# A change to a kernel

A Trainium2 kernel in raw Bass. Each change is traced through the code before it is run; then its result is given, and at the end why.

## The inputs

From the reference program:

~~~python
D_MODEL = 1024
BATCH = 1
SEQ = 512
DEPTH = 2
N_A = DEPTH // 2
N_B = DEPTH - N_A
H_A = 4
DK_A = D_MODEL // H_A
DV_A = 2 * DK_A
WIDTH_A = H_A * DV_A
CHUNK = 128
ROPE_BASE_A = 10000.0
H_B = 16
QK_NOPE = 128
QK_ROPE = 64
V_HEAD = 128
Q_LORA = 768
KV_LORA = 512
WIDTH_B = H_B * V_HEAD
Q_BLOCK = 128
ROPE_BASE_B = 10000.0
IN_A = H_A * DK_A * 2 + WIDTH_A + WIDTH_A
IN_B = Q_LORA + WIDTH_B
DEEPNORM_ALPHA = (2.0 * DEPTH) ** 0.25
DEEPNORM_BETA = (8.0 * DEPTH) ** -0.25
DEPTH_2 = 1
MIX_WIDTH = D_MODEL
POOL_WIDTH = MIX_WIDTH // 2
POOL_WINDOWS = (2, 4, 8, 16)
N_POOL_GROUPS = len(POOL_WINDOWS)
POOL_GROUP = POOL_WIDTH // N_POOL_GROUPS
NA_WIDTH = MIX_WIDTH - POOL_WIDTH
NA_HEAD_DIM = 64
NA_HEADS = NA_WIDTH // NA_HEAD_DIM
GRID_W = 64
WIN_ROWS = 8
WIN_COLS = 16
COL_BLOCK = 16
COL_BAND = 2 * WIN_COLS
N_COL_BLOCKS = GRID_W // COL_BLOCK
D_FF = 4 * D_MODEL
IN_WIDTH = POOL_WIDTH + 3 * NA_WIDTH
EPS = 1e-6
_drawn_inputs = setup_inputs
def setup_inputs(seed=0):
    out = dict(first_inputs(seed))
    for name, value in second_inputs(seed + 1).items():
        if name != "x":
            out[name + "_2"] = value
    return out
def setup_inputs(seed=0):
    import zlib
    import numpy as np
    out = dict(_drawn_inputs(seed))
    spreads = {}
    factors = {'b_q_norm': 8.0,
     'kv_norm': 8.0,
     'norm_mix_g_2': 4.723,
     'norm_mlp_g_2': 3.364,
     'final_g_2': 2.868}
    for name, (base, spread) in spreads.items():
        noise = np.random.default_rng([zlib.crc32(name.encode()), seed]).standard_normal(out[name].shape)
        drawn = base * np.exp(spread * noise) if base else spread * noise
        out[name] = __import__('jax').numpy.asarray(drawn.astype(out[name].dtype))
    for name, factor in factors.items():
        out[name] = (out[name] * factor).astype(out[name].dtype)
    return out
~~~

## The kernel

This version passes the check below. Parts that the changes do not touch are left out, as marked.

~~~python
from contextlib import ExitStack
import numpy as np
import concourse.bass as bass
from concourse import mybir
F32 = mybir.dt.float32
F32R = mybir.dt.float32r
BF16 = mybir.dt.bfloat16
ALU = mybir.AluOpType
ACT = mybir.ActivationFunctionType
AX = mybir.AxisListType.X
P = 128
SEQ = 512
DM = 1024
TT = SEQ // P
KX = DM // P
# ... lines 16 to 19 left out
HA, DKA, DVA = 4, 256, 512
# ... lines 21 to 23 left out
KQ, KC = QLORA // P, KVLORA // P
# ... lines 25 to 38 left out
PAD = 8
PANEL = 2304
PAN = 2048
# ... lines 42 to 45 left out
BO = M0 + 3 * PAIRS
L0 = BO + 8
WO = L0 + 8
UP = WO + 4
# ... lines 50 to 52 left out
COL_CG, COL_QG, COL_PS = 0, KC, KC + KQ
COLS = COL_PS + 4
# ... lines 55 to 59 left out
class Own:
    def __init__(self, eng, sem):
        self.eng, self.sem, self.n, self.i, self.per = eng, sem, 0, 0, 0
    def mark(self, ins):
        ins.then_inc(self.sem, 1)
        self.n += 1
# ... lines 66 to 72 left out
def program(nc, t, out):
    with ExitStack() as ctx:
        def sb(name, shape, dt=F32, where=ctx):
            return where.enter_context(nc.sbuf_tensor(name, shape, dt))
        def gap(name, lines, where=ctx):
            if lines:
                sb(name, [P, 16 * lines], F32, where)
        def sem(name):
            return ctx.enter_context(nc.semaphore(name))
        bank = [ctx.enter_context(nc.psum_tensor(f"bank{i}", [P, 512], F32)) for i in range(8)]
# ... lines 83 to 90 stand in the diff
        grow = sb("grow", [P, DM])
        ident = sb("ident", [P, P])
        cols = sb("cols", [P, COLS])
# ... lines 94 to 97 left out
        first_layer = ctx.enter_context(ExitStack())
        oT = sb("oT", [P, HA * VT, SEQ], F32, first_layer)
        with ExitStack() as h:
# ... lines 101 to 110 left out
        with ExitStack() as h:
# ... lines 112 to 114 left out
            rows = sb("rows", [P, 2, DM], F32, h)
# ... lines 116 to 147 left out
        with ExitStack() as h:
            bT = sb("bT", [P, HB, SEQ], F32, h)
            gap("gap_br", 1, h)
            br_hi = sb("br_hi", [P, 4, SEQ], F32R, h)
            br_lo = sb("br_lo", [P, 4, SEQ], F32R, h)
            rows2 = sb("rows2", [P, 2, DM], F32, h)
        with ExitStack() as h:
# ... lines 155 to 162 stand in the diff
            with ExitStack() as f:
                nv_hi = sb("nv_hi", [P, 2, 2 * NBLK, P], F32R, f)
                nv_lo = sb("nv_lo", [P, 2, 2 * NBLK, P], F32R, f)
                gap("gap_nz", 1, f)
# ... lines 167 to 173 stand in the diff
                    npt_lo = sb("npt_lo", [P, 2, SEQ], F32R, g)
                gap("gap_upad", 136, f)
                with ExitStack() as g:
# ... lines 177 to 188 stand in the diff
                cr_hi = sb("cr_hi", [P, 4, SEQ], F32R, f)
                cr_lo = sb("cr_lo", [P, 4, SEQ], F32R, f)
        with ExitStack() as h:
            hid = sb("hid", [P, KF, SEQ], F32, h)
            gap("gap_dr", 1, h)
# ... lines 194 to 196 left out
        landed = [sem(f"landed{i}") for i in range(2)]
        first = [sem(f"first{c}") for c in range(3)]
        zeros = sem("zeros")
        w_hi = sem("w_hi")
# ... lines 201 to 203 left out
        half_done = sem("half_done")
        aux = {n: sem(f"ld_{n}") for n in ("x", "const", "decay", "kr", "rows", "rows2", "ropeb", "bias",
# ... lines 206 to 216 left out
        ar_h = sem("ar_h")
        ar_l = sem("ar_l")
# ... lines 219 to 291 left out
        l_w = sem("l_w")
        l_wl = sem("l_wl")
        l_v = sem("l_v")
        l_vt = sem("l_vt")
        l_u = sem("l_u")
        l_up = sem("l_up")
        l_q = sem("l_q")
        l_qhi = sem("l_qhi")
        l_qlo = sem("l_qlo")
        l_pool = sem("l_pool")
        l_phi = sem("l_phi")
        l_plo = sem("l_plo")
        l_mix = sem("l_mix")
        l_mo = sem("l_mo")
        l_bhi = sem("l_bhi")
        l_blo = sem("l_blo")
        e_s = sem("e_s")
        e_nb = sem("e_nb")
        e_exp = sem("e_exp")
# ... lines 311 to 314 left out
        e_tlo = sem("e_tlo")
        e_o = sem("e_o")
        e_oc = sem("e_oc")
# ... lines 318 to 320 left out
        o_st = sem("o_st")
        z_g = sem("z_g")
# ... lines 323 to 330 stand in the diff
            if p in APART:
                return whi_a, wlo_a
            i = (p + sum(p > b for b in APART)) % 2
            return whi[i], wlo[i]
        def split_dots(pe, dst, a_hi, a_lo, b_hi, b_lo, start, stop):
            pe.matmul(dst, a_hi, b_hi, start=start, stop=False)
            pe.matmul(dst, a_hi, b_lo, start=False, stop=False)
            return pe.matmul(dst, a_lo, b_hi, start=False, stop=stop)
        block = ctx.enter_context(nc.Block())
        @block.sync
        def _(sp):
            def load(p, width=PAN, n=0):
                if p >= 2:
                    sp.wait_ge(w_lo, 2 * n + 2 * (p - 1))
                sp.dma_start(stage[p % 2][:, 0:width],
                             t["w"][bass.ds(n + p, 1), :, 0:width].rearrange("a p n -> (a p) n")
                             ).then_inc(landed[p % 2], 16)
            for c in range(4):
                r = slice(c * 512, (c + 1) * 512)
                sp.dma_start(stage[0][:, r], t["w"][0, :, r]).then_inc(first[c] if c < 3 else landed[0], 16)
# ... lines 351 to 353 left out
            sp.dma_start(cols[:, :], t["cols"]).then_inc(aux["const"], 16)
# ... lines 355 to 383 left out
            with sp.Fori(0, (L0 + 2 - BO) // 2) as i:
                for j in range(2):
                    load(BO + 3 + j, PAN, 2 * i)
            load(L0 + 5)
            def band(hp):
                b = hp % 2
                if hp >= 2:
                    sp.wait_ge(l_blo, hp - 1)
                grid = t["v_spill"].rearrange("(r c) n -> r c n", c=GRID)
                for j in range(NBLK):
                    for half in range(2):
                        sp.dma_start(nv[:, b, 2 * j + half, :],
                                     grid[4 * half:4 * half + 4, BAND_START[j]:BAND_START[j] + BAND,
                                          hp * P:(hp + 1) * P]).then_inc(vld[b], 16)
# ... lines 398 to 409 stand in the diff
            for q in range(TT - 1):
                sp.wait_ge(r_h, 2 * TT + q + 1)
                sp.dma_start(out[q * P:(q + 1) * P, :], xres[:, q, :]).then_inc(o_st, 16)
            sp.wait_ge(r_h, 3 * TT)
            sp.dma_start(out[SEQ - P:SEQ, 512:DM], xres[:, TT - 1, 512:DM]).then_inc(o_st, 16)
            sp.wait_ge(o_st, 16 * (TT + 1))
        @block.gpsimd
        def _(pool):
            def split_lo(p, width=PAN, n=0):
                for s in range(2):
                    pool.wait_ge(w_hi, 2 * n + (2 * p + s + 1))
                    r = slice(s * width // 2, (s + 1) * width // 2)
                    hi, lo = parts(p)
                    pool.tensor_tensor(lo[:, r], stage[p % 2][:, r], hi[:, r].bitcast(F32), ALU.subtract
                                       ).then_inc(w_lo, 1)
# ... lines 425 to 434 left out
            for kk in range(4):
                pool.wait_ge(ar_h, kk + 1)
                if kk == 3:
                    pool.wait_ge(a_o, 4 * HA)
                pool.tensor_tensor(ar_lo[:, kk, :], oT[:, kk, :], ar_hi[:, kk, :].bitcast(F32), ALU.subtract
                                   ).then_inc(ar_l, 1)
            split_lo(AO + 1)
            with pool.Fori(0, (B0 - AO - 2) // 2) as i:
                for j in range(2):
                    split_lo(AO + 2 + j, PAN, 2 * i)
            for p in range(B0, M0):
                split_lo(p)
            with pool.Fori(0, PAIRS // 2) as i:
                for j in range(6):
                    split_lo(M0 + j, PANEL if j % 3 == 0 else PAN, 6 * i)
# ... lines 450 to 456 stand in the diff
                pool.wait_ge(w_hi, 2 * p + s // 2 + 1)
                last = pool.tensor_tensor(lo[:, r], stage[p % 2][:, r], hi[:, r].bitcast(F32), ALU.subtract)
                if s % 2:
                    last.then_inc(w_lo, 1)
# ... lines 461 to 467 left out
            band_lo(0)
            for m in range(NS):
# ... lines 470 to 484 stand in the diff
                for j in range(2):
                    split_lo(UP + 1 + j, PAN, 2 * i)
            split_lo(PANELS - 1)
        @block.tensor
        def _(pe):
            def panel(p, nk):
                return [w[:, 0:PANEL // nk * nk if nk == KQ else PAN].rearrange("p (k n) -> p k n", k=nk)
                        for w in parts(p)]
            def need(p, n, nk, k):
                if k in (0, nk // 2):
                    pe.wait_ge(w_lo, 2 * n + (2 * p + 1 + (k > 0)))
            def tiles(p, n, nk, parts, moving, lo, hi, before, signal):
                wh, wl = panel(p, nk)
                for m in range(lo, hi):
                    before(m)
                    for k in range(nk):
                        if m == lo:
                            need(p, n, nk, k)
                        c = slice(m * P, (m + 1) * P)
                        last = split_dots(pe, parts[m][:, :], wh[:, k, c], wl[:, k, c],
                                          moving[0][:, k, :], moving[1][:, k, :], k == 0, k == nk - 1)
                    last.then_inc(signal, 1)
            def token_tiles(p, n, nk, k0, dst, start, stop, before, signal):
                wh, wl = panel(p, nk)
                for q in range(TT):
# ... lines 510 to 516 left out
                    if stop:
                        last.then_inc(signal, 1)
                if not stop:
                    last.then_inc(half_done, 1)
            def nothing(_):
# ... lines 522 to 529 left out
            def first_product(src, ready, count, round_, p, signal, turned):
# ... lines 531 to 545 left out
                half(1, 0).then_inc(signal, 1)
# ... lines 547 to 549 left out
                half(1, 1).then_inc(signal, 1)
# ... lines 551 to 555 left out
                half(0, 3).then_inc(half_done, 1)
                half(1, 2, 2, 4).then_inc(signal, 1)
                half(1, 3).then_inc(signal, 1)
            def project_out(p0, nk, hi, lo, a0, free=None, turn=None, order=range(TT)):
                def half(n, j, first):
                    wh, wl = panel(p0 + j, 2)
                    for b in range(2):
                        kk = 2 * j + b
                        need(p0 + j, n, 2, b)
                        pe.wait_ge(ar_l, 2 * n + (a0 + kk + 1))
# ... lines 566 to 573 left out
                    last.then_inc(half_done, 1)
# ... lines 575 to 579 left out
                for q, j in LAST:
# ... lines 581 to 584 left out
                    for kk, c in ((0, 0), (0, 1), (1, 0), (1, 1)) if q == 0 else ((0, 0), (1, 0), (0, 1), (1, 1)):
                        if q == 0 and c == 0:
                            need(p, 0, 2, kk)
                            pe.wait_ge(ar_l, a0 + nk - 3 + 2 * j + kk)
# ... lines 589 to 594 left out
                    if (q, j) == (3, 0):
                        last.then_inc(half_done, 1)
            A, B, E, O = bank[0:4], bank[4:8], bank[0::2], bank[1::2]
# ... lines 598 to 600 left out
            def rest(h, n):
# ... lines 602 to 611 left out
                tiles(A0 + 4, n, KX, A, (xhi, xlo), 0, 2, lambda m: pe.wait_ge(a_vlo, 4 * h + (m + 1)), a_g)
# ... lines 613 to 645 left out
            with pe.Fori(1, HA) as h:
                n = 6 * h
                tiles(A0, n, KX, B, (xhi, xlo), 0, 2, lambda m: pe.wait_ge(a_ot, 4 * h + (m + 1)), a_qk)
                tiles(A0 + 1, n, KX, B[2:], (xhi, xlo), 0, 2, lambda m: pe.wait_ge(a_ot, 4 * h + (m + 3)),
# ... lines 650 to 680 left out
            with pe.Fori(0, PAIRS // 2) as it:
                for s in range(2):
# ... lines 683 to 713 left out
                    def turn(e, i):
# ... lines 715 to 719 left out
                        src = q * (q + 1) // 2 * P + kt * P
# ... lines 721 to 769 left out
            first_product(h_tok, r_h, 0, 2, L0, l_v, 1)
# ... lines 771 to 796 stand in the diff
                q, c = b // 2, b % 2
                r, w = slice(q * P, (q + 1) * P), slice(c * 512, c * 512 + 512)
# ... lines 799 to 818 stand in the diff
                    pe.wait_ge(l_qlo, 4 * hp + 4)
                    pe.wait_ge(l_dup, 4 * hp + 4)
                for e in range(2):
# ... lines 822 to 825 left out
                    pe.matmul(o, z[:, 0, e, j * P:(j + 1) * P], keys[0], start=True, stop=False)
# ... lines 827 to 836 stand in the diff
                        a = (2 * e + half) * P
                        last = pe.transpose(bank[6 + m % 2][:, a:a + P], nt[:, m % 3, e, half * P:(half + 1) * P],
                                            ident[:, :])
                last.then_inc(e_t, 1)
# ... lines 841 to 847 stand in the diff
                    pe.wait_ge(l_blo, hp + 1)
                pe.wait_ge(e_tlo, m + 1)
                for half in range(2):
                    p_ = [x[:, m % 2, :].rearrange("p (e a n) -> p e a n", e=2, a=2)[:, :, half, :]
                          for x in (npt_hi, npt_lo)]
                    last = split_dots(pe, bank[3 - m % 2][:, 0:256],
                                      nv_hi[:, hp % 2, 2 * j + half, :], nv_lo[:, hp % 2, 2 * j + half, :],
# ... lines 855 to 902 stand in the diff
                if q == 3:
                    turn_x(h2_tok, r_h, TT, j)
                for kk, c in ((0, 0), (0, 1), (1, 0), (1, 1)) if q == 0 else ((0, 0), (1, 0), (0, 1), (1, 1)):
                    if q == 0 and c == 0:
                        need(WO + 2 + j, 0, 2, kk)
                        pe.wait_ge(ar_l, A0_WO + KX - 3 + 2 * j + kk)
                    last = mixed(4 + 2 * j + kk, 2 * q + c)
                    if j == 1 and kk == 1:
                        last.then_inc(y_done, 1)
                if (q, j) == (3, 0):
                    last.then_inc(half_done, 1)
            for s in range(2):
                pe.wait_ge(xt_lo, 3 * KX + 4 * (s + 1))
                r = slice(256 * s, 256 * s + 256)
# ... lines 917 to 937 left out
        def _(act):
            def split_hi(p, used=None, count=0, width=PAN, n=0):
                act.wait_ge(landed[p % 2], 8 * n + 16 * (p // 2 + 1))
                if used is not None:
                    act.wait_ge(used, count)
                for s in range(2):
                    r = slice(s * width // 2, (s + 1) * width // 2)
                    act.activation(parts(p)[0][:, r], stage[p % 2][:, r], ACT.Copy).then_inc(w_hi, 1)
            def copy(dst, src, signal, scale=1.0):
                act.activation(dst, src, ACT.Copy, scale=scale).then_inc(signal, 1)
# ... lines 948 to 1020 left out
            for c in range(4):
                r = slice(c * 512, (c + 1) * 512)
                act.wait_ge(first[c] if c < 3 else landed[0], 16)
# ... lines 1024 to 1028 left out
            act.sem_inc(w_hi, 2)
            act.wait_ge(xt_lo, KX)
            act.dma_start(xres[:, :, :], t["x"]).then_inc(aux["x"], 16)
            A, B, E, O = bank[0:4], bank[4:8], bank[0::2], bank[1::2]
# ... lines 1033 to 1069 left out
            def outputs(k):
                if k == HA * VT - 4:
                    act.wait_ge(a_ot, 4 * HA + 4)
                elif k == 4:
                    act.dma_start(rows[:, :, :], t["ln"][0]).then_inc(aux["rows"], 16)
                    split_hi(AO + 1, a_g, 4 * HA + 4)
            project_out(AO, HA * VT, oT, ar_hi, HA, outputs)
            norms(0, ln=0, scratch=gate[:, :, :].rearrange("p (t a) n -> p t (a n)", a=2), round_=1, next_panel=B0,
                  done=HA + 7)
# ... lines 1079 to 1172 left out
            def outputs_b(k):
                if k == 4:
                    split_hi(BO + 1, m_g, 2 * PAIRS + 2)
# ... lines 1176 to 1182 left out
            norms(TT, ln=1, rms=0, squares_to=h_tok, scratch=mixT[:, 0:4, :].rearrange("p (t a) n -> p t (a n)", a=2),
                  round_=2, next_panel=L0, done=HA + 16)
            act.wait_ge(r_h, TT)
            act.dma_start(grow[:, :], t["grow"][1]).then_inc(aux["grow"], 16)
            act.dma_start(wp[:, :, :], t["wp"]).then_inc(aux["wp"], 16)
# ... lines 1188 to 1197 stand in the diff
            def static(b):
                act.wait_ge(aux["static"], 16)
                for e in range(2):
                    other = slice(DHN * (1 - e), DHN * (1 - e) + DHN)
                    for a in range(2):
                        copy(nz[b][other, 1 + 2 * a, e, :], mixT[other, a, :], l_mk)
            def band_hi(hp):
                b = hp % 2
                act.wait_ge(vld[b], 128 * (hp // 2 + 1))
                if hp >= 2:
                    act.wait_ge(e_o, 4 * (hp - 1))
# ... lines 1209 to 1215 stand in the diff
                    act.wait_ge(l_mix, g)
                copy(pool_hi[:, :], win[:, 0, 0:SEQ], l_phi)
# ... lines 1218 to 1224 stand in the diff
                for e in range(2):
                    f = slice(DHN * e, DHN * e + DHN)
                    copy(by_block(z[f, 0, e, :]), from_rows(bank[0][f, :]), l_qhi)
            def keys(hp):
                z = nz[hp % 2]
                act.wait_ge(l_q, 2 * hp + 2)
                for e in range(2):
# ... lines 1232 to 1263 stand in the diff
                    act.wait_ge(e_nb, 2 * (i + 1))
                    if i >= 3:
                        act.wait_ge(e_t, i - 2)
                    for e in range(2):
                        act.activation(nt[:, i % 3, e, :], bank[4 + i % 2][:, e * 256:(e + 1) * 256], ACT.Exp,
                                       scale=-1.0, bias=nsm[:, i % 3, 0, e:e + 1],
                                       accum_out=nsm[:, i % 3, 1, e:e + 1]).then_inc(e_exp, 1)
                if 2 <= i < NS + 2:
                    m = i - 2
                    act.wait_ge(e_t, m + 1)
                    if m >= 2:
                        act.wait_ge(e_o, m - 1)
# ... lines 1276 to 1287 stand in the diff
                    queries(3)
                if i == 10:
# ... lines 1290 to 1309 stand in the diff
                    act.wait_ge(e_o, m + 1)
                    for e in range(2):
# ... lines 1312 to 1317 stand in the diff
            norms(2 * TT, rms=1, squares_to=h2_tok, round_=3, next_panel=UP, done=HA + 20)
            act.wait_ge(r_h, 2 * TT)
            act.dma_start(grow[:, :], t["grow"][2]).then_inc(aux["grow"], 16)
            def hidden(m, i):
# ... lines 1322 to 1324 left out
                if m % 2:
                    split_hi(UP + 2 + m // 2, u_m, 4 * i + (m + 1), PAN, 2 * i)
# ... lines 1327 to 1359 left out
        def _(dve):
            own = Own(dve, dv)
            def lo_of(dst, src, hi, signal):
                dve.tensor_tensor(dst, src, hi.bitcast(F32), ALU.subtract).then_inc(signal, 1)
            def lo_scaled(dst, src, scale, hi, signal):
                dve.scalar_tensor_tensor(out=dst, in0=src, scalar=scale, in1=hi.bitcast(F32), op0=ALU.mult,
                                         op1=ALU.subtract).then_inc(signal, 1)
            def first_tiles(src, hi, lo, a0, k0=0, count=4):
                for kk in range(k0, k0 + count):
                    dve.wait_ge(ar_h, a0 + kk + 1)
                    lo_of(lo[:, kk, :], src[:, kk, :], hi[:, kk, :], ar_l)
            def project_out(nk, src, hi, lo, a0):
                with dve.Fori(1, nk // 4) as i:
                    for kk in range(4):
                        dve.wait_ge(ar_h, 4 * i + (a0 + kk + 1))
# ... lines 1375 to 1485 left out
            A, B, E, O = bank[0:4], bank[4:8], bank[0::2], bank[1::2]
# ... lines 1487 to 1553 left out
            dve.wait_ge(aux["rows"], 16)
# ... lines 1555 to 1564 left out
            def rotate(src, signal):
# ... lines 1566 to 1571 left out
                dve.tensor_tensor(rtmp[:, 0, :], rtmp[:, 0, :], rtmp[:, 1, :], ALU.add).then_inc(signal, 1)
# ... lines 1573 to 1598 left out
            def pairs(it, last=False):
                for s in range(2):
# ... lines 1601 to 1643 left out
                    def gated(e, src):
                        dve.wait_ge(m_o, c(2, e + 1))
                        dve.wait_ge(m_gt, c(2, e + 3))
                        dve.tensor_tensor(gt[:, e, :], src[:, :], gt[:, e, :], ALU.mult).then_inc(m_og, 1)
# ... lines 1648 to 1667 left out
            dve.wait_ge(aux["rows2"], 16)
            dve.wait_ge(aux["grow"], 16)
# ... lines 1670 to 1677 stand in the diff
            def pooled(g, first=0, last=4):
                if first == 0:
                    dve.wait_ge(l_up, g + 1)
                    if g:
                        dve.wait_ge(l_plo, g)
                for level in range(g + 1):
# ... lines 1684 to 1690 stand in the diff
                                                   src[:, lo + ahead:hi + ahead], ALU.add))
# ... lines 1692 to 1698 stand in the diff
                dve.scalar_tensor_tensor(out=win[:, 0, 0:SEQ], in0=dst[:, PAD:PAD + SEQ], scalar=1.0 / WINDOWS[g],
                                         in1=u, op0=ALU.mult, op1=ALU.subtract).then_inc(l_pool, 1)
            def pooled_lo(g):
                dve.wait_ge(l_phi, g + 1)
                lo_of(pool_lo[:, :], win[:, 0, 0:SEQ], pool_hi[:, :], l_plo)
            def queries(hp):
                z = nz[hp % 2]
                for e in range(2):
                    f, other = (slice(DHN * x, DHN * x + DHN) for x in (e, 1 - e))
                    dve.wait_ge(l_qhi, 4 * hp + e + 1)
                    lo_of(by_block(z[other, 0, e, :]), from_rows(bank[0][f, :]), by_block(z[f, 0, e, :]), l_qlo)
                    dve.tensor_copy(z[f, 1, e, :], z[f, 0, e, :].bitcast(F32)).then_inc(l_dup, 1)
            def keys(hp):
                z = nz[hp % 2]
                for e in range(2):
                    f, other = (slice(DHN * x, DHN * x + DHN) for x in (e, 1 - e))
                    dve.wait_ge(l_qhi, 4 * hp + e + 3)
                    lo_scaled(z[f, 3, e, :], bank[1][f, :], SCALE_N, z[f, 2, e, :], l_qlo)
                    dve.tensor_copy(z[other, 2, e, :], z[f, 2, e, :].bitcast(F32)).then_inc(l_dup, 1)
            def normalise(m):
                dve.wait_ge(e_exp, 2 * m + 2)
# ... lines 1720 to 1724 left out
            def turned(m):
                dve.wait_ge(e_thi, m + 1)
                if m >= 2:
                    dve.wait_ge(e_o, m - 1)
# ... lines 1729 to 1752 stand in the diff
                    at = BAND_START[j] - BLK * j + 16
                    dve.wait_ge(e_s, i + 1)
                    if i >= 3:
                        dve.wait_ge(e_exp, 2 * (i - 2))
# ... lines 1757 to 1761 left out
                if 1 <= i <= NS:
# ... lines 1763 to 1767 left out
                if i == 4:
                    queries(2)
                if i == 6:
                    keys(2)
                if i == 8:
# ... lines 1773 to 1786 stand in the diff
                dve.wait_ge(u_r, 4 * i + (m + 5))
# ... lines 1788 to 1799 left out
            def gather(q, c):
                w = slice(c * 512, (c + 1) * 512)
# ... lines 1802 to 1817 left out
            dve.tensor_scalar(small[:, 0, 0:1], small[:, 3, 0:1], 1.0 / DM, RMS_EPS, ALU.mult, ALU.add).then_inc(z_g, 1)
            gather(q, 1).then_inc(n_x, 1)
            dve.wait_ge(n_x, 4 * TT + 1)
            dve.tensor_tensor(hid[:, 9, :], xres[:, q, 512:DM], grow[:, 512:DM], ALU.mult).then_inc(z_g, 1)
# ... lines 1822 to 1824 left out
            dve.tensor_scalar(xres[:, q, 512:DM], hid[:, 9, :], small[:, 2, 0:1], None, ALU.mult).then_inc(r_h, 1)
def panels(w, nk, width):
    k, n = w.shape
    x = w.reshape(k // (nk * P), nk, P, n // width, width).transpose(3, 0, 2, 1, 4)
    return x.reshape(-1, P, nk * width)
def kernel(**inputs):
# ... lines 1831 to 1833 left out
    a_in, b_in, n_in = f["a_w_in"][0], f["b_w_in"][0], f["w_in_2"][0]
    groups = []
    for h in range(HA):
# ... lines 1837 to 1839 left out
        groups += [panels(q, KX, 256), panels(k, KX, 256), panels(v, 4, 512), panels(g, KX, 256)]
    groups += [panels(f["a_w_out"][0], 2, DM)]
    groups += [panels(f["kv_w_down"][:, :KVLORA], 4, 512), panels(b_in[:, :512], 4, 512),
               panels(b_in[:, 512:QLORA], KX, 256)]
    uq = f["b_w_uq"][0].reshape(QLORA, HB, NOPE + ROPE)
    up = f["kv_w_up"].reshape(KVLORA, HB, NOPE + VH)
    for n in range(PAIRS):
        a, b = 2 * n, 2 * n + 1
        groups += [panels(np.concatenate([uq[:, a, :NOPE], uq[:, b, :NOPE], uq[:, a, NOPE:], uq[:, b, NOPE:]], 1),
                          KQ, 384),
                   panels(np.concatenate([up[:, a, :NOPE], up[:, b, :NOPE], up[:, a, NOPE:], up[:, b, NOPE:]], 1),
# ... lines 1851 to 1860 stand in the diff
        w[at:at + len(g), :, :g.shape[2]] = g
        at += len(g)
    assert at == PANELS
    def column(v):
        return v.reshape(-1, P).T
    x = f["x"].reshape(SEQ, DM)
    a = {"w": w, "x": x.reshape(TT, P, DM).transpose(1, 0, 2), "xT": x.T.reshape(KX, P, SEQ).transpose(1, 0, 2)}
    a["cols"] = np.concatenate([column(f["kv_norm"]), column(f["b_q_norm"][0]), column(f["pool_scale_2"][0])], 1)
    a["ln"] = np.broadcast_to(np.stack([f["ln_g"], f["ln_b"]], 1)[:, None], (2, P, 2, DM))
    a["grow"] = np.broadcast_to(np.stack([f["norm_mix_g_2"][0], f["norm_mlp_g_2"][0], f["final_g_2"]])[:, None],
                                (3, P, DM))
    kr = f["kv_w_down"][:, KVLORA:]
    a["wkr"] = np.concatenate([kr, kr], 1).reshape(KX, P, P).transpose(1, 0, 2)
    a["wp"] = f["w_pool_2"][0].transpose(1, 0, 2)
# ... lines 1875 to 1918 left out
~~~

## The check

Each version is built for the chip and then run in the instruction-level simulator with its race detector on. The run must end, and the outputs must be finite and agree with the reference within bounds. A version can fail by a data race, a semaphore race, a deadlock, NaN or inf, wrong values, a read of memory that it has not written, or a refusal by the build. The simulator fills memory that was never written with NaN and refuses most reads of bytes that still belong to an earlier tile.

## Change 1, to the kernel above

~~~diff
--- before.py
+++ after.py
@@ -83,8 +83,16 @@
         stage = [sb(f"stage{i}", [P, PANEL]) for i in range(2)]
         whi = [sb(f"whi{i}", [P, PANEL], F32R) for i in range(2)]
         wlo = [sb(f"wlo{i}", [P, PANEL], F32R) for i in range(2)]
-        whi_a = sb("whi_a", [P, PAN], F32R)
-        wlo_a = sb("wlo_a", [P, PAN], F32R)
+        with ExitStack() as h:
+            whi_a = sb("whi_a", [P, PAN], F32R, h)
+            wlo_a = sb("wlo_a", [P, PAN], F32R, h)
+        with ExitStack() as h:
+            wp_hi = sb("wp_hi", [P, 4, P], F32R, h)
+            wp_lo = sb("wp_lo", [P, 4, P], F32R, h)
+            pool_hi = sb("pool_hi", [P, SEQ], F32R, h)
+            win = sb("win", [P, 2, SEQ + 2 * PAD], F32, h)
+            upad_b = sb("upad_b", [P, 2, SEQ + 2 * PAD], F32, h)
+        gap("gap_a", 256)
         xhi = sb("xhi", [P, KX, SEQ], F32R)
         xlo = sb("xlo", [P, KX, SEQ], F32R)
         xres = sb("xres", [P, TT, DM])
@@ -155,8 +163,6 @@
             mixT = sb("mixT", [P, 4, SEQ], F32, h)
             with ExitStack() as f:
                 wp = sb("wp", [P, 4, P], F32, f)
-                wp_hi = sb("wp_hi", [P, 4, P], F32R, f)
-                wp_lo = sb("wp_lo", [P, 4, P], F32R, f)
             mixN = sb("mixN", [P, 4, SEQ], F32, h)
             with ExitStack() as f:
                 h_tok = sb("h_tok", [P, TT, DM], F32, f)
@@ -167,7 +173,8 @@
                 nz = [sb(f"nz{i}", [P, 4, 2, SEQ], F32R, f) for i in range(2)]
                 bias = sb("bias", [P, HN, ROWS, BIAS_W], F32, f)
                 with ExitStack() as g:
-                    upad = sb("upad", [P, 4, SEQ + 2 * PAD], F32, g)
+                    upad_a = sb("upad_a", [P, 2, SEQ + 2 * PAD], F32, g)
+                    gap("gap_edge", 66, g)
                     edge = sb("edge", [P, 4, 2 * PAD], F32, g)
                 with ExitStack() as g:
                     npt_hi = sb("npt_hi", [P, 2, SEQ], F32R, g)
@@ -177,12 +184,9 @@
                     v_tok = sb("v_tok", [P, TT, SEQ], F32, g)
                 nv = sb("nv", [P, 2, 2 * NBLK, P], F32, f)
                 with ExitStack() as g:
-                    win = sb("win", [P, 2, SEQ + 2 * PAD], F32, g)
-                    pool_hi = sb("pool_hi", [P, SEQ], F32R, g)
-                    pool_lo = sb("pool_lo", [P, SEQ], F32R, g)
-                with ExitStack() as g:
                     nt = sb("nt", [P, 3, 2, 256], F32, g)
                     nsm = sb("nsm", [P, 3, 3, 2], F32, g)
+                    pool_lo = sb("pool_lo", [P, SEQ], F32R, g)
             with ExitStack() as f:
                 h2_tok = sb("h2_tok", [P, TT, DM], F32, f)
                 gap("gap_cr", 1, f)
@@ -323,8 +327,11 @@
         z_out = sem("z_out")
         steps = [(hp, j) for hp in range(HN // 2) for j in range(NBLK)]
         NS = len(steps)
+        upad = [upad_a[:, 0, :], upad_a[:, 1, :], upad_b[:, 0, :], upad_b[:, 1, :]]
         def by_block(x):
             return x.rearrange("p (j r c) -> p j r c", j=NBLK, r=ROWS)
+        mixed_in = [mixT[:, 0, :], mixT[:, 1, :], mixN[:, 0, :], mixN[:, 1, :],
+                    mixN[:, 2, :], mixN[:, 3, :], mixT[:, 2, :], mixT[:, 3, :]]
         def from_rows(x):
             return x.rearrange("p (r j c) -> p j r c", j=NBLK, r=ROWS)
         def parts(p):
@@ -398,12 +405,12 @@
             sp.wait_ge(vst, 16)
             band(0)
             band(1)
-            for p in range(L0 + 6, WO + 2):
+            load(L0 + 6)
+            load(L0 + 7)
+            band(2)
+            band(3)
+            for p in range(WO, UP):
                 load(p)
-            band(2)
-            load(WO + 2)
-            band(3)
-            load(WO + 3)
             with sp.Fori(0, (PANELS - UP) // 2) as i:
                 for j in range(2):
                     load(UP + j, PAN, 2 * i)
@@ -450,7 +457,7 @@
             with pool.Fori(0, (L0 - BO) // 2) as i:
                 for j in range(2):
                     split_lo(BO + j, PAN, 2 * i)
-            for p in range(L0, L0 + 7):
+            for p in range(L0, L0 + 6):
                 split_lo(p)
             def quarter(p, s):
                 (hi, lo), r = parts(p), slice(s * PAN // 4, (s + 1) * PAN // 4)
@@ -470,15 +477,16 @@
                 if m == 0:
                     band_lo(1)
                 if m in (2, 3):
-                    quarter(L0 + 7, 2 * (m - 2))
-                    quarter(L0 + 7, 2 * (m - 2) + 1)
+                    quarter(L0 + 6, 2 * (m - 2))
+                    quarter(L0 + 6, 2 * (m - 2) + 1)
                 if m in (6, 7):
-                    quarter(WO, 2 * (m - 6))
-                    quarter(WO, 2 * (m - 6) + 1)
+                    quarter(L0 + 7, 2 * (m - 6))
+                    quarter(L0 + 7, 2 * (m - 6) + 1)
                 if m in (7, 11):
                     band_lo(m // 4 + 1)
                 if m >= 12:
-                    quarter(WO + 1, m - 12)
+                    quarter(WO, m - 12)
+            split_lo(WO + 1)
             for p in range(WO + 2, UP + 1):
                 split_lo(p)
             with pool.Fori(0, (PANELS - UP - 2) // 2) as i:
@@ -771,26 +779,38 @@
             def mix(g):
                 pe.wait_ge(l_wl, 1)
                 pe.wait_ge(l_plo, g + 1)
-                pe.wait_ge((l_vt, l_up, l_mo, l_mo)[g], (2, 2, 1, 2)[g])
-                split_dots(pe, bank[2 + g % 2][:, :], wp_hi[:, g, :], wp_lo[:, g, :], pool_hi[:, :], pool_lo[:, :],
+                if g < 3:
+                    pe.wait_ge((l_vt, l_up, l_up)[g], (2, 2, 3)[g])
+                else:
+                    pe.wait_ge(e_oc, 2 * NS)
+                split_dots(pe, bank[(2, 3, 0, 2)[g]][:, :], wp_hi[:, g, :], wp_lo[:, g, :], pool_hi[:, :], pool_lo[:, :],
                            True, True).then_inc(l_mix, 1)
-            def qk(hp, m, i):
-                p, k = L0 + 4 + hp, i // 3
+            def feature(p, m, i, signal):
+                k = i // 3
                 wh, wl = panel(p, KX)
-                if i == 0:
-                    if hp:
-                        pe.wait_ge(l_qlo, 4 * (hp - 1) + 2 * (m + 1))
-                    else:
-                        pe.wait_ge((l_vt, l_up)[m], 1)
                 if m == 0 and i % 3 == 0:
                     need(p, 0, KX, k)
                 left, right = ((wh, xhi), (wh, xlo), (wl, xhi))[i % 3]
                 last = pe.matmul(bank[m][:, :], left[:, k, m * P:(m + 1) * P], right[:, k, :], start=i == 0,
                                  stop=i == 23)
                 if i == 23:
-                    last.then_inc(l_q, 1)
+                    last.then_inc(signal, 1)
+            def qk(hp, m, i):
+                if i == 0:
+                    if hp:
+                        pe.wait_ge(l_qlo, 4 * (hp - 1) + 2 * (m + 1))
+                    else:
+                        pe.wait_ge((l_vt, l_up)[m], 1)
+                feature(L0 + 3 + hp, m, i, l_q)
+            def u_late(m, i):
+                if i == 0:
+                    pe.wait_ge(l_qlo, (14, 16)[m])
+                feature(L0 + 7, m, i, l_u)
             def fill(g):
-                qk(1 + g // 48, g % 48 // 24, g % 24)
+                if g < 144:
+                    qk(1 + g // 48, g % 48 // 24, g % 24)
+                else:
+                    u_late((g - 144) // 24, g % 24)
             A0_WO = HA * VT + HB
             def mixed(kk, b):
                 wh, wl = panel(WO + kk // 2, 2)
@@ -799,20 +819,19 @@
                 hi, lo = (xhi, xlo) if kk < 4 else (cr_hi, cr_lo)
                 return split_dots(pe, bank[b][:, :], hi[:, kk % 4, r], lo[:, kk % 4, r], wh[:, kk % 2, w],
                                   wl[:, kk % 2, w], kk == 0, kk == KX - 1)
-            def early(v):
-                kk, b = v // 2, v % 2
-                if b == 0:
-                    need(WO + kk // 2, 0, 2, kk % 2)
-                    pe.wait_ge(ar_l, A0_WO + kk + 1)
-                if kk == 0:
-                    pe.wait_ge(l_qlo, (14, 16)[b])
-                mixed(kk, b)
+            def early(b):
+                pe.wait_ge((l_mo, l_up)[b], (3, 4)[b])
+                for kk in range(2):
+                    if b == 0:
+                        need(WO, 0, 2, kk)
+                        pe.wait_ge(ar_l, A0_WO + kk + 1)
+                    mixed(kk, b)
             def pairs(i):
                 hp, j = steps[i]
-                if i < 2:
-                    pe.wait_ge((l_vt, l_up)[i], 3)
-                else:
+                if i >= 2:
                     pe.wait_ge(e_exp, 2 * (i - 1))
+                elif i == 0:
+                    pe.wait_ge(l_vt, 3)
                 if i == 0:
                     pe.wait_ge(l_mk, 8)
                 if j == 0:
@@ -827,10 +846,10 @@
                     last = pe.matmul(o, z[:, 1, e, j * P:(j + 1) * P], keys[1], start=False, stop=True)
                 last.then_inc(e_s, 1)
             def turns(m):
-                if m < 2:
-                    pe.wait_ge((l_vt, l_up)[m], 4)
-                else:
+                if m >= 2:
                     pe.wait_ge(e_tlo, m - 1)
+                elif m == 0:
+                    pe.wait_ge(l_vt, 4)
                 pe.wait_ge(e_p, 2 * m + 2)
                 for e in range(2):
                     for half in range(2):
@@ -841,7 +860,7 @@
             def values(m):
                 hp, j = steps[m]
                 if m == 0:
-                    pe.wait_ge(l_mo, 4)
+                    pe.wait_ge(l_mo, 2)
                 if m >= 2:
                     pe.wait_ge(e_oc, 2 * (m - 1))
                 if j == 0:
@@ -855,48 +874,47 @@
                                       p_[0], p_[1], half == 0, half == 1)
                 last.then_inc(e_o, 1)
             tiles(L0 + 2, 0, KX, O[0:], (xhi, xlo), 0, 2, nothing, l_u)
-            tiles(L0 + 3, 0, KX, O[2:], (xhi, xlo), 0, 1, nothing, l_u)
-            mix(0)
-            tiles(L0 + 3, 0, KX, O[2:], (xhi, xlo), 1, 2, nothing, l_u)
-            mix(1)
             for i in range(24):
                 qk(0, 0, i)
-            mix(2)
+            mix(0)
             for i in range(24):
                 qk(0, 1, i)
             for g in range(24):
                 fill(g)
-            mix(3)
+            mix(1)
+            done = 24
             for i in range(NS + 3):
                 if i < NS:
                     pairs(i)
-                if i < 10:
-                    for g in range(24 + 12 * i, 30 + 12 * i):
-                        fill(g)
-                if 12 <= i < 18:
-                    early((0, 1, 3, 4, 6, 7)[i - 12])
+                more = 6 if i < 10 else 4 if i < NS else 0
+                for g in range(done, done + more):
+                    fill(g)
                 if 2 <= i < NS + 2:
                     turns(i - 2)
-                if i < 10:
-                    for g in range(30 + 12 * i, 36 + 12 * i):
-                        fill(g)
-                if i in (13, 15):
-                    early(2 if i == 13 else 5)
-                if i == NS + 2:
-                    pe.wait_ge(e_exp, 2 * NS)
-                    for kk in range(2):
-                        for b in (4, 5):
-                            mixed(kk, b)
+                for g in range(done + more, done + 2 * more):
+                    fill(g)
+                done += 2 * more
+                if i == NS:
+                    mix(2)
+                if i > NS:
+                    early(i - NS - 1)
                 if i >= 3:
                     values(i - 3)
-            for kk in range(2):
-                for b in (6, 7, 2, 3):
-                    if kk == 0:
-                        pe.wait_ge((e_oc, e_tlo)[b // 6], NS * (2, 1)[b // 6])
-                    last = mixed(kk, b)
-            last.then_inc(half_done, 1)
-            for kk in (2, 3):
-                for b in range(2, 8):
+            for b in (4, 5, 6, 7, 3):
+                pe.wait_ge((e_oc, e_exp, e_tlo)[b // 2 - 1], NS * (2, 2, 1)[b // 2 - 1])
+                for kk in range(2):
+                    mixed(kk, b)
+            mix(3)
+            for b in (0, 1, 2, 3, 4, 5, 6, 7):
+                if b == 2:
+                    pe.wait_ge(l_mo, 4)
+                    for kk in (0, 1):
+                        last = mixed(kk, b)
+                    last.then_inc(half_done, 1)
+                for kk in (2, 3):
+                    if b == 0:
+                        need(WO + 1, 0, 2, kk % 2)
+                        pe.wait_ge(ar_l, A0_WO + kk + 1)
                     last = mixed(kk, b)
             last.then_inc(half_done, 1)
             for q, j in LAST:
@@ -1188,10 +1206,11 @@
             act.dma_start(mixT[:, 0:2, :], t["static"]).then_inc(aux["static"], 16)
             split_hi(L0 + 2, y_done, 4 * TT)
             act.wait_ge(aux["wp"], 16)
-            copy(wp_hi[:, :, :], wp[:, :, :], l_w)
             for q in range(TT):
                 act.wait_ge(l_v, q + 1)
                 copy(v_tok[:, q, :], E[q][:, :], l_vt)
+            act.wait_ge(half_done, HA + 17)
+            copy(wp_hi[:, :, :], wp[:, :, :], l_w)
             split_hi(L0 + 3, l_v, TT)
             act.wait_ge(l_vt, TT)
             act.dma_start(t["v_spill"].rearrange("(t p) n -> p t n", p=P), v_tok[:, :, :]).then_inc(vst, 16)
@@ -1209,7 +1228,7 @@
                 copy(nv_hi[:, b, :, :], nv[:, b, :, :], l_bhi)
             def padded(g):
                 act.wait_ge(l_u, g + 1)
-                copy(upad[:, g, PAD:PAD + SEQ], O[g][:, :], l_up)
+                copy(upad[g][:, PAD:PAD + SEQ], bank[(1, 3, 0, 1)[g]][:, :], l_up)
             def pooled_hi(g):
                 act.wait_ge(l_pool, g + 1)
                 if g:
@@ -1218,7 +1237,7 @@
             def mixed(g):
                 act.wait_ge(l_mk, 8)
                 act.wait_ge(l_mix, g + 1)
-                copy(mixT[:, g, :], bank[2 + g % 2][:, :], l_mo, cols[:, COL_PS + g:COL_PS + g + 1])
+                copy(mixT[:, g, :], bank[(2, 3, 0, 2)[g]][:, :], l_mo, cols[:, COL_PS + g:COL_PS + g + 1])
             def queries(hp):
                 z = nz[hp % 2]
                 act.wait_ge(l_q, 2 * hp + 1)
@@ -1232,32 +1251,25 @@
                     f = slice(DHN * e, DHN * e + DHN)
                     copy(z[f, 2, e, :], bank[1][f, :], l_qhi, SCALE_N)
             def mixed_hi(kk):
-                if kk < 4:
-                    copy(xhi[:, kk, :], mixT[:, kk, :], ar_h)
+                if 2 <= kk < 6:
+                    act.wait_ge(e_oc, 8 * (kk - 1))
                 else:
-                    act.wait_ge(e_oc, 8 * (kk - 3))
-                    copy(cr_hi[:, kk - 4, :], mixN[:, kk - 4, :], ar_h)
+                    act.wait_ge(l_mo, (1, 2, 0, 0, 0, 0, 3, 4)[kk])
+                copy((xhi[:, kk, :] if kk < 4 else cr_hi[:, kk - 4, :]), mixed_in[kk], ar_h)
             padded(0)
             static(0)
             pooled_hi(0)
             padded(1)
             split_hi(L0 + 4, l_u, 2)
             static(1)
-            padded(2)
+            queries(0)
+            mixed(0)
             pooled_hi(1)
-            mixed(0)
-            padded(3)
-            split_hi(L0 + 5, l_u, 4)
-            mixed(1)
-            pooled_hi(2)
-            queries(0)
-            mixed(2)
             keys(0)
-            pooled_hi(3)
-            split_hi(L0 + 6, l_q, 2)
+            split_hi(L0 + 5, l_q, 2)
             band_hi(0)
             queries(1)
-            mixed(3)
+            mixed(1)
             band_hi(1)
             for i in range(NS + 3):
                 if i < NS:
@@ -1276,12 +1288,12 @@
                     copy(npt_hi[:, m % 2, :], bank[6 + m % 2][:, :], e_thi)
                 if i == 2:
                     keys(1)
-                    split_hi(L0 + 7, l_q, 4)
+                    split_hi(L0 + 6, l_q, 4)
                 if i == 4:
                     queries(2)
                 if i == 6:
                     keys(2)
-                    split_hi(WO, l_q, 6)
+                    split_hi(L0 + 7, l_q, 6)
                 if i == 7:
                     band_hi(2)
                 if i == 8:
@@ -1290,20 +1302,24 @@
                     keys(3)
                 if i == 11:
                     band_hi(3)
-                if i == 10:
+                if i in (12, 13):
+                    w, r = WO % 2, slice((i - 12) * 1024, (i - 11) * 1024)
+                    act.wait_ge(landed[w], 16 * (WO // 2 + 1))
+                    act.wait_ge(l_q, 8)
+                    act.activation(parts(WO)[0][:, r], stage[w][:, r], ACT.Copy).then_inc(w_hi, 1)
+                if i == 13:
+                    padded(2)
+                if i == 15:
+                    pooled_hi(2)
+                if i == NS:
+                    padded(3)
                     mixed_hi(0)
                     mixed_hi(1)
-                if i == 11:
+                if i == NS + 1:
+                    mixed(2)
                     mixed_hi(2)
-                    mixed_hi(3)
-                if i in (12, 13):
-                    w, r = (WO + 1) % 2, slice((i - 12) * 1024, (i - 11) * 1024)
-                    act.wait_ge(landed[w], 16 * ((WO + 1) // 2 + 1))
-                    act.wait_ge(l_q, 8)
-                    act.activation(parts(WO + 1)[0][:, r], stage[w][:, r], ACT.Copy).then_inc(w_hi, 1)
-                if i in (12, 13, 15):
-                    act.wait_ge(e_s, 12)
-                    mixed_hi((4, 5, 0, 6)[i - 12])
+                if i == NS + 2:
+                    pooled_hi(3)
                 if i >= 3:
                     m = i - 3
                     hp, j = steps[m]
@@ -1312,6 +1328,12 @@
                         f = slice(DHN * e, DHN * e + DHN)
                         dst = mixN[f, hp, :].rearrange("p (r c) -> p r c", r=ROWS)[:, :, j * BLK:(j + 1) * BLK]
                         copy(dst, bank[3 - m % 2][f, e * P:(e + 1) * P].rearrange("p (r c) -> p r c", r=ROWS), e_oc)
+            split_hi(WO + 1, l_u, 4)
+            mixed_hi(3)
+            act.wait_ge(e_s, 12)
+            for kk in (4, 5, 6):
+                mixed_hi(kk)
+            mixed(3)
             mixed_hi(7)
             split_hi(WO + 2, half_done, HA + 18)
             split_hi(WO + 3, half_done, HA + 19)
@@ -1670,8 +1692,9 @@
             norms(TT, ln=1, rms=0, gb=rows2, centred=h_tok, result=h_tok, round_=2)
             dve.wait_ge(l_w, 1)
             lo_of(wp_lo[:, :, :], wp[:, :, :], wp_hi[:, :, :], l_wl)
-            own.mark(dve.memset(upad[:, :, 0:PAD], 0.0))
-            own.mark(dve.memset(upad[:, :, PAD + SEQ:], 0.0))
+            for u in (upad_a, upad_b):
+                own.mark(dve.memset(u[:, :, 0:PAD], 0.0))
+                own.mark(dve.memset(u[:, :, PAD + SEQ:], 0.0))
             own.settle()
             dve.wait_ge(aux["edge"], 16)
             dve.wait_ge(vst, 16)
@@ -1684,7 +1707,7 @@
                     back = 1 if level == 0 else 2 ** (level - 1)
                     ahead = 0 if level == 0 else back
                     lo, hi = (back, SEQ + 2 * PAD - ahead) if level == 0 else (lo + back, hi - ahead)
-                    src = upad[:, g, :] if level == 0 else win[:, (g + level) % 2, :]
+                    src = upad[g] if level == 0 else win[:, (g + level) % 2, :]
                     dst = win[:, (g + 1 + level) % 2, :]
                     if first <= level < last:
                         own.mark(dve.tensor_tensor(dst[:, lo:hi], src[:, lo - back:hi - back],
@@ -1692,7 +1715,7 @@
                         own.settle()
                 if last <= g:
                     return
-                u = upad[:, g, PAD:PAD + SEQ]
+                u = upad[g][:, PAD:PAD + SEQ]
                 own.mark(dve.tensor_tensor(dst[:, PAD:2 * PAD], dst[:, PAD:2 * PAD], edge[:, g, 0:PAD], ALU.mult))
                 own.mark(dve.tensor_tensor(dst[:, SEQ:SEQ + PAD], dst[:, SEQ:SEQ + PAD], edge[:, g, PAD:], ALU.mult))
                 own.settle()
@@ -1729,24 +1752,16 @@
                 lo_of(npt_lo[:, m % 2, :], bank[6 + m % 2][:, :], npt_hi[:, m % 2, :], e_tlo)
             def mixed_lo(kk):
                 dve.wait_ge(ar_h, HA * VT + HB + kk + 1)
-                if kk < 4:
-                    lo_of(xlo[:, kk, :], mixT[:, kk, :], xhi[:, kk, :], ar_l)
-                else:
-                    lo_of(cr_lo[:, kk - 4, :], mixN[:, kk - 4, :], cr_hi[:, kk - 4, :], ar_l)
+                lo, hi = ((xlo, xhi) if kk < 4 else (cr_lo, cr_hi))
+                lo_of(lo[:, kk % 4, :], mixed_in[kk], hi[:, kk % 4, :], ar_l)
             pooled(0)
             pooled_lo(0)
             pooled(1)
+            queries(0)
             pooled_lo(1)
-            pooled(2)
-            pooled_lo(2)
-            pooled(3, 0, 2)
-            queries(0)
-            pooled(3, 2)
             keys(0)
-            pooled_lo(3)
             queries(1)
             dve.wait_ge(aux["bias"], 16)
-            dve.wait_ge(l_plo, 4)
             for i in range(NS + 2):
                 if i < NS:
                     hp, j = steps[i]
@@ -1773,14 +1788,22 @@
                     queries(3)
                 if i == 10:
                     keys(3)
+                if i == 13:
+                    pooled(2, 0, 2)
+                if i == 14:
+                    pooled(2, 2)
+                if i == 15:
+                    pooled_lo(2)
+                if i == NS:
+                    pooled(3, 0, 2)
                     mixed_lo(0)
                     mixed_lo(1)
-                if i == 11:
-                    mixed_lo(2)
-                    mixed_lo(3)
-                if i in (12, 13, 15):
-                    mixed_lo((4, 5, 0, 6)[i - 12])
-            mixed_lo(7)
+                if i == NS + 1:
+                    pooled(3, 2)
+            mixed_lo(2)
+            pooled_lo(3)
+            for kk in range(3, KX):
+                mixed_lo(kk)
             dve.wait_ge(aux["grow"], 32)
             norms(2 * TT, rms=1, result=h2_tok, round_=3)
             def squared(m, i):
@@ -1851,10 +1874,12 @@
                           KC, 512),
                    panels(b_in[:, QLORA + n * 256:QLORA + (n + 1) * 256], KX, 256)]
     groups += [panels(f["b_w_out"][0], 2, DM)]
-    groups += [panels(n_in[:, 1536:2048], 4, 512), panels(n_in[:, :512], KX, 256)]
+    groups += [panels(n_in[:, 1536:2048], 4, 512), panels(n_in[:, :256], KX, 256)]
     groups += [panels(np.concatenate([n_in[:, a + P * n:a + P * n + P] for a in (512, 1024)], 1), KX, 256)
                for n in range(HN // 2)]
-    groups += [panels(f["w_out_2"][0], 2, DM), panels(f["w_up_2"][0], KX, 256), panels(f["w_down_2"][0], 2, DM)]
+    groups += [panels(n_in[:, 256:512], KX, 256)]
+    rows = f["w_out_2"][0].reshape(KX, P, DM)[[0, 1, 4, 5, 6, 7, 2, 3]].reshape(DM, DM)
+    groups += [panels(rows, 2, DM), panels(f["w_up_2"][0], KX, 256), panels(f["w_down_2"][0], 2, DM)]
     w = np.zeros((PANELS, P, PANEL), np.float32)
     at = 0
     for g in groups:
~~~

### Trace

1. The diff, in its order.
 - Memory: `whi_a`/`wlo_a` now share bytes with `wp_hi, wp_lo, pool_hi, win, upad_b`, followed by `gap_a` of 256 lines. `upad` is split into `upad_a` and `upad_b`, and `pool_lo` moves after `nsm`.
 - Names: `upad` becomes a list, and `mixed_in` is added.
 - sync: panels L0+6 and L0+7, then bands 2 and 3, then WO..UP-1.
 - gpsimd: quarters shift by one panel, and `split_lo(WO + 1)` follows the loop.
 - tensor: `mix` banks (2,3,0,2), `u_late`, `early`, `pairs`, `turns`, `values`, and a new tail.
 - scalar: `wp_hi` copy moved later, `padded`, `mixed`, `mixed_hi`, new step schedule.
 - vector: memsets, `pooled`, `mixed_lo`, new schedule.
 - host: U columns 256:512 become panel L0+7, and W_out rows are permuted.

2. Sizes of the shared area. `whi_a`+`wlo_a` take 2·2048·4 = 16384 bytes. The second set takes wp 2·2048, pool_hi 2048, win 2·528·4 = 4224, upad_b 4224, total 14592. `gap("gap_a", 256)` is 256·64 = 16384 bytes. If leaving an inner stack returns its bytes, the gap covers the larger branch exactly, as elsewhere in the kernel. In the `g` scope, `upad_a` 4224 + gap 66·64 = 4224 equals the old `upad` 8448, so `edge` stays put. `pool_lo` after nt (6144) and nsm (72) starts at 6240; the scope's size is 8288, against the old win+pool_hi+pool_lo 8320. Nothing grows.

3. Is `whi_a` dead when `wp_hi` is written? `parts(p)` returns it for `p in APART`, whose value is unseen. ACT now waits `half_done, HA + 17` before `copy(wp_hi...)`, after the four `v_tok` copies. The old second term of `first_product` marks half_done at `half(0, 3).then_inc(half_done, 1)`; `done=HA+16` precedes the L0 product, so HA+17 means L0's part of V is read. That wait shows L0 is apart, and L0+1 would use the ordinary pair. Is WO+2 or another later panel also apart? The later half_done waits HA+18 and HA+19 for WO+2 and WO+3 still stand. Since `whi[i]` alternates using the count of APART members below p, L0 in the set makes L0+1, L0+2 alternate consistently. Does `half_done` reach HA+17 independently of `wp_hi`? V's product does not wait on l_w, so yes. GpSimd read whi_a and wrote wlo_a before the same matmuls read them, which orders the `wp_lo` write through l_w.

4. Vector memset of `upad_b`, after `dve.wait_ge(l_w, 1)`: l_w follows half_done HA+17, so those bytes are free. `upad_a` is at the old address. `win` and `pool_hi` writes come later. Closed.

5. Panel order. Host: V two panels L0, L0+1; U first 256 at L0+2; QK at L0+3..L0+6; U second at L0+7; WO at L0+8. `feature(L0 + 3 + hp)` and `feature(L0 + 7)` match. GpSimd splits L0..L0+5 beforehand, L0+6 in m=2,3, L0+7 in 6,7, WO in 12..15, then WO+1, then WO+2..UP. Each panel once, ascending. ACT: L0+3, L0+4, L0+5, L0+6 at i=2, L0+7 at i=6, WO halves at 12,13, WO+1 after the loop. Ascending too.

6. High-part buffer reuse. Split L0+4 waits `l_u, 2`: L0+2 is read. L0+5 waits `l_q, 2`: L0+3. L0+6 waits l_q 4, L0+7 l_q 6, WO l_q 8 (L0+6), WO+1 `l_u, 4` (L0+7). All are same-parity predecessors. WO+2 waits HA+18: the tail's first mark comes after kk 0,1 on bank 2, the last use of panel WO. WO+3 waits HA+19, after kk 2,3 on all banks: WO+1. Closed.

7. Loads. load(p) waits w_lo 2(p-1), so stage of p-2 is split. Bands 2 and 3 now sit after L0+7. `band(2)` waits l_blo 1 and `band(3)` waits l_blo 2. L0+7's load waits for w_lo through L0+5, which GpSimd does before `band_lo(0)`. Band waits then hold sync till band_lo(1), at m=0, and WO's load itself waits for w_lo through L0+6, split at m=2,3. Fine.

8. PE fills: i<10 uses 12 each from 24 to 144; i=10..15 uses 8 each, 144..192, so u_late m=0 runs i=10..12, m=1 i=13..15. Its bank 0 start waits l_qlo 14, which is queries(3)'s pair (4·3+2); bank 1 waits 16, keys(3). DVE's `queries(3)` is at i=8 and keys(3) at i=10. PE m=0 at i=10 needs l_qlo 14: DVE's i=8 work needs e_s ≤ 9. No cycle. Bank 1 at i=13 needs keys(3) from ACT i=10, DVE i=10. Fine. `need(L0+7)` for k=0 and 4 at i=10 and 11: GpSimd quarters at m=6,7; ACT split at i=6 waits l_q 6, i.e. fills through 96 (i=5). Fine.

9. padded(2) on ACT at i=13 waits l_u 3, issued by PE at i=12, inside its fills before or after turns(10). PE's `turns(10)` at i=12 needs e_p from DVE normalise(10) and exp 10. ACT had those earlier. Bank 0 write of u lands in `upad_b`; is bank 0's next use safe? mix(2) waits l_up 3 and l_plo 3, at i=NS=16 on PE.

10. DVE pooled(2): `wait l_up 3`, l_plo 2 at i=13; DVE in i=13 waits before for e_s 14. ACT reaches padded(2) at i=13 after exp(13), which needs e_nb from DVE's i=13, before pooled. Then mixed values(10) on ACT follows. pooled_hi(2) at i=15 waits l_pool 3, issued by DVE i=14. DVE i=14 needs e_s 15 from PE i=14: PE at i=14 needs e_exp 26 (exp 12) and values(11) needs e_oc of step 9; ACT has passed both. The `pooled_lo(2)` at DVE i=15 waits l_phi 3. DVE i=15's other work includes normalise(14) and turned of an earlier step. ACT i=15 waits `e_nb, 2·16`, set in DVE i=15 before the tail. No cycle.

11. The U1 tile on bank 1 waits for its readers, and `padded(3)` at i=16 waits l_u 4, made at PE i=15. l_mix order: mix(2) at PE i=16. mixed(2) on ACT at i=17 waits l_mix 3. mix(2) needs l_plo 3 from DVE i=15. Fine.

12. Does `early` deadlock? PE i=17 calls early(0): waits l_mo 3, need(WO,k) and ar_l for kk 0,1. l_mo 3 is ACT i=17's mixed(2), needing l_mix 3 from PE i=16: fine. ACT i=17 before that: i=17 has `2 <= i < 18`, m=15: wait e_t 16, which is PE turns(15) in PE i=17, issued before early in program order. Good; then e_o 14, i.e. values(13) in PE i=16. Fine. ar_l for kk 0,1 is DVE i=16 `mixed_lo(0)`, which needs ar_h from ACT i=16's mixed_hi. ACT i=16 before it: m=14, e_t 15 (PE i=16), e_o 13 (PE i=15). Good. DVE i=16: pooled(3,0,2) waits l_up 4 from padded(3): good.

13. PE i=18: early(1) waits l_up 4: good. values(15) needs e_tlo 16, from DVE `turned(15)` at DVE i=17, which waits e_thi 16 and e_o 14. DVE i=17 then pooled(3,2) and mixed_lo(2). ACT i=18: pooled_hi(3) waits l_pool 4, from DVE i=17: good, and l_plo 3. Then values copies.

14. Who else shares bytes with `pool_lo`? It now follows `nsm`, and `win` is outside nt, so `nt` during steps does not overlap pooled(2), pooled(3). But `upad_a` shares a scope with npt_hi/npt_lo: npt occupies 2·4096 = 8192 bytes, covering upad_a. upad[0], upad[1] are last read in pooled(1), before the DVE loop. Is npt_hi written after that? ACT's first npt write waits e_t, which needs e_p from DVE in the loop. `edge` sits at 8448, beyond 8192, so pooled(2), pooled(3) reading `edge` late is safe.

15. Late use of `mixT`, `wp`, and `h_tok` scope: mixT[:,2,:] is written at i=17; static uses mixT 0:2, and mixed waits l_mk 8. ACT static copies precede mixed(0); closed. mixT 2:4 vs `wp`: separate buffer preceding mixN in a popped scope, so `wp` shares bytes with mixN. wp's readers: ACT copy and DVE lo_of, before e_oc copies. Closed by l_wl through mix(0).

16. `cr_hi/cr_lo` in scope f: located after the popped g scope with nt, nsm and now `pool_lo`. That scope's g begins after `nv`; cr starts at the same offset as `nt`. cr_hi is 8192 bytes: nt 6144, nsm to 6216, pool_lo 6240..8288. So cr_hi[:,3,:] (6144..8192) overlaps pool_lo, as does cr_lo's first 96 bytes. cr_hi[:,0..2] overlaps nt. Indices: `mixed_hi(kk)` for kk=4,5,6 writes cr_hi 0,1,2; kk=7 writes cr_hi 3 after `mixed(3)`, which waits l_mix 4, i.e. mix(3) has read pool_lo. cr_lo 0: DVE mixed_lo(4) writes 8192..10240, overlapping pool_lo's last 96 bytes (8192..8288).

17. Is that write ordered after mix(3)'s read? DVE: `mixed_lo(2); pooled_lo(3); for kk in range(3, KX): mixed_lo(kk)`. mixed_lo(4) waits ar_h for kk=4 only. ACT gives it via `for kk in (4,5,6): mixed_hi(kk)` before `mixed(3)`, whose waits are l_up/e_s 12 and l_mo 0/e_oc. 

18. Steps 16 and 17 misplace `cr_hi`. The diff context shows it in a later `with ExitStack() as f` holding `h2_tok`, `gap_cr`, then `cr_hi`. h2_tok is 16384 bytes and the gap 64, so `cr_hi` begins at 16448 from that base. `nv_hi`+`nv_lo`+`gap_nz` also end at 16448, so `cr_hi`/`cr_lo` (16384 bytes) lie exactly on `nz[0]`, away from `pool_lo`. The last reader of nz[0] is step 11 (hp=2), and `act.wait_ge(e_s, 12)` precedes kk=4. DVE's `cr_lo` follows through ar_h. Closed.

19. `xhi` is overwritten by mixed_hi(0) at i=16. The last reader of the old `xhi` and `xlo` is u_late; `padded(3)` just before waits `l_u, 4`. Closed.

20. PSUM. `values(0)` (bank 3) waits l_mo 2, so both mixed copies are out. mix(2) on bank 0 waits l_up 3; early(0) waits l_mo 3; early(1) on bank 1 waits l_up 4. In the tail, banks 4,5 wait e_exp 32, banks 6,7 e_tlo 16, bank 3 e_oc 32; mix(3) on bank 2 waits e_oc 32, and its readout is awaited by `l_mo, 4` before kk=0 restarts it. Banks 5 and 7 lose their U tiles; pairs(1) and turns(1) drop only those waits, and the old U tiles entered these banks with `nothing`.

21. Removed `dve.wait_ge(l_plo, 4)`: it guarded `win`/`pool_hi` against `nt` and `nsm`. These no longer share bytes, so the guard has no object.

22. Values. `mixed_in` order is pooled 0,1, heads 4..7, pooled 2,3; the host permutation [0,1,4,5,6,7,2,3] matches. ar_h and ar_l rise in kk order 0..7 on both engines. PE applies kk 0,1 once per bank (early for 0,1; the first tail for 3..7; b=2 late), then kk 2,3 on all eight.

23. Split pooling: `pooled(2, 0, 2)` returns since 2 <= 2; `pooled(2, 2)` finishes level 2. `pooled(3)` waits l_plo 3 before rewriting `win`, after ACT's l_phi 3 read.

24. No fault was found. The riskiest new access is `wp_hi`, `win` and `upad_b` over `whi_a`/`wlo_a`; `act.wait_ge(half_done, HA + 17)` with l_w closes it, as far as the unseen APART allows. The forecast is a pass.

Verdict before the run: it passes the check (chance of passing: 80 in 100).

### Result

The version passed the check. It also gave the right result on a Trainium2 chip.

## Why change 1 passed

A near version failed with a data race:

~~~text
RaceCondition: Single-core race (core 0)
READ(mixT) without proper synchronization with prior op WRITE(mixT) which is Activation instruction #690, but this READ is only synchronized with Activation instructions through #683.
Prior Instruction I-6213 : ACT Activation wait:S[l_mix]>=4 out=[dt.float32@mixT_set+1536:[[2048, 128], [1, 512]]] in=[dt.float32@bank2_set:[[512, 128], [1, 512]], 0, dt.float32@cols_set+13:[[14, 128], [1, 1]], 0] func=ActivationFunctionType.Copy  update:S[l_mo]++1
[cut]
~~~

From that version to this one:

~~~diff
--- before.py
+++ after.py
@@ -1254,4 +1254,6 @@
                 if 2 <= kk < 6:
                     act.wait_ge(e_oc, 8 * (kk - 1))
+                else:
+                    act.wait_ge(l_mo, (1, 2, 0, 0, 0, 0, 3, 4)[kk])
                 copy((xhi[:, kk, :] if kk < 4 else cr_hi[:, kk - 4, :]), mixed_in[kk], ar_h)
             padded(0)
~~~

The tightest place comes soon after the ScalarE step loop: `mixed(3)` writes `mixT[:, 3, :]`, and `mixed_hi(7)` follows at once and reads it as `mixed_in[7]`. Both run on one engine, so program order alone does not make the read safe. What keeps it right is `act.wait_ge(l_mo, (1, 2, 0, 0, 0, 0, 3, 4)[kk])`, which gives l_mo >= 4 for kk = 7.

The near version lacks that `else` branch. Its message names the write: I-6213, waiting l_mix >= 4, output at mixT+1536 (3·512), updating l_mo, so it is `mixed(3)`. The printed part does not name the reader. VectorE's `mixed_lo(7)` waits the ar_h that `mixed_hi(7)` raises after `mixed(3)`, and the repair changes only `mixed_hi`, so the reader synchronized only through #683 is `mixed_hi(7)`.

Blocks 0, 1 and 2 had indirect cover: `values(0)` waits l_mo 2 and `early(0)` waits l_mo 3, and ScalarE later waits e_o signals sent after those. Before the change `values(0)` waited l_mo 4, which covered block 3 too; now the e_o chain ends before `mixed(3)`.

The rule comes from the message. The Trainium skill's VectorE page supports it: a same-engine read-after-write needs a semaphore, with a stale ScalarE operand measured. The near version on a chip: not run.

The trace in hindsight. The forecast was right, but no step closed the deciding read: step 18 closed the `cr_hi` bytes, yet nothing tested `mixed(3)` followed by `mixed_hi(7)`.

Step 16: "cr starts at the same offset as `nt`" is false; `cr_hi` starts at 16384 + 64 = 16448, on `nz[0]`, as step 18 says.

Step 17: "whose waits are l_up/e_s 12 and l_mo 0/e_oc" is false. `mixed(3)` waits l_mk 8 and l_mix 4; kk 4 and 5 wait e_oc 24 and 32, kk 6 waits l_mo 3, kk 7 l_mo 4.

Step 24 calls the `whi_a` overlay riskiest; the near run shows a race elsewhere. Step 13's "and l_plo 3" is false: `pooled_hi(3)` waits l_pool 4 and, by the printed `act.wait_ge(l_mix, g)`, l_mix 3, which `mix(2)` raises at PE i=16. Step 3 rested on the left-out `APART`; the pass settles it in the simulator.

To carry over. When a reschedule moves a producer next to its consumer on the same ScalarE queue, check that the consumer waits for the producer's own semaphore count (or stands behind an explicit drain), or that an earlier indirect wait chain still reaches that count.
